# Multi-layer transformer forward pass: three attention types, gated feed-forward blocks, norms

A Trainium2 kernel in raw Bass, and a series of changes to it. Each change is traced through the code, then its result is given.

The residual stream stays in `XT` as eight feature blocks of 512 tokens, and the main matmul operands are split into a high and a low part so that `three` can add three products in PSUM. `build` runs Python generators that queue instructions on five `Eng` lists, while evictions, norms and gate work wait as closures in `later`, from which `pump` emits one step at a time in list order. `Eng.do` returns a `Tok` that counts increments of the engine's semaphore, and `Eng.wait` queues a wait on such a token. `Slots` hands out 34 operand tiles, 9 `FS` slots and 8 PSUM banks, each with the tokens its next user must wait for; `get` calls `wanted()`, which pumps, when none is free.

## The inputs

The reference program's inputs, by name, type and shape:

~~~text
x: float32 [1, 512, 1024]
norm1_g: float32 [1, 1024]
w_in: float32 [1, 1024, 2056]
b_forget: float32 [1, 8]
w_pool: float32 [1, 4, 128, 128]
pool_scale: float32 [1, 512]
w_out: float32 [1, 1024, 1024]
norm2_g: float32 [1, 1024]
w_gate: float32 [1, 1024, 2816]
w_up: float32 [1, 1024, 2816]
w_down: float32 [1, 2816, 1024]
final_g: float32 [1024]
attn_norm_g_2: float32 [2, 1024]
ffn_norm_g_2: float32 [2, 1024]
da_w_qkv_2: float32 [1, 1024, 3072]
da_lam_q1_2: float32 [1, 64]
da_lam_k1_2: float32 [1, 64]
da_lam_q2_2: float32 [1, 64]
da_lam_k2_2: float32 [1, 64]
da_subln_g_2: float32 [1, 128]
da_w_o_2: float32 [1, 1024, 1024]
mla_w_in_2: float32 [1, 1024, 672]
mla_q_norm_g_2: float32 [1, 384]
mla_kv_norm_g_2: float32 [1, 256]
mla_w_uq_2: float32 [1, 384, 1536]
mla_w_ukv_2: float32 [1, 256, 2048]
mla_w_o_2: float32 [1, 1024, 1024]
ffn_w_up_2: float32 [2, 1024, 5632]
ffn_conv_w_2: float32 [2, 3, 5632]
ffn_conv_b_2: float32 [2, 5632]
ffn_w_down_2: float32 [2, 2816, 1024]
final_norm_g_2: float32 [1024]
~~~

## The kernel

This version passes the check below. Parts that the changes do not touch are left out, as marked.

~~~python
from contextlib import ExitStack
import concourse.bass as bass
from concourse import mybir
P = 128
S = 512
D = 1024
NF = 22
SLOT = 1024
FW = 528
EPS = 1e-6
PARTS = (range(0, 4), range(4, 8), range(8, 11))
BIG = float(2.0 ** 100)
F32 = mybir.dt.float32
F32R = mybir.dt.float32r
ALU = mybir.AluOpType
ACT = mybir.ActivationFunctionType
AX = mybir.AxisListType
C_ID, C_MA, C_MC, C_ONE = 0, 128, 256, 384
C_SEL = 512
C_BASE = 520
C_CDA, C_SDA = 522, 554
C_CML, C_SML = 586, 650
C_WF = 714
C_END = 778
V_N1, V_N2, V_FG, V_AN, V_FN, V_PS, V_QN, V_KN, V_SL, V_CV = 0, 8, 16, 24, 40, 56, 60, 63, 65, 66
V_END = 66 + 352
class Tok:
    def __init__(self, sem, val):
        self.sem, self.val = sem, val
class Eng:
    def __init__(self, sem):
        self.sem, self.n, self.q, self.seen = sem, 0, [], {}
    def wait(self, *toks):
        for t in toks:
            if isinstance(t, (list, tuple)):
                self.wait(*t)
            elif t is not None and self.seen.get(id(t.sem), 0) < t.val:
                self.seen[id(t.sem)] = t.val
                self.q.append(("w", t.sem, t.val))
    def do(self, fn, sig=True):
        self.q.append(("i", fn, sig))
        if sig:
            self.n += 1
            return Tok(self.sem, self.n)
        return None
    def run(self, e):
        for it in self.q:
            if it[0] == "w":
                e.wait_ge(it[1], it[2])
            elif it[0] == "d":
                it[1](e).then_inc(it[2], 16)
            elif it[2]:
                it[1](e).then_inc(self.sem, 1)
            else:
                it[1](e)
class Slot:
    def __init__(self, i):
        self.i, self.free, self.ready = i, [], []
class Slots:
    def __init__(self, n, wanted):
        self.fr = [Slot(i) for i in range(n)]
        self.wanted = wanted
    def get(self):
        while not self.fr:
            self.wanted()
        s = self.fr.pop(0)
        s.ready = []
        return s
    def put(self, s, *toks):
        s.free = list(toks)
        self.fr.append(s)
def build(nc, a, out):
    with ExitStack() as ctx:
        def sb(name, shape, dt):
            return ctx.enter_context(nc.sbuf_tensor(name, shape, dt))
        def sem(name):
            return ctx.enter_context(nc.semaphore(name))
        NT, NFS, NB, NRAW, NSP = 34, 9, 8, 2, 3
        XT = sb("XT", [P, 8, S], F32)
        RAW = sb("RAW", [P, NRAW, SLOT], F32)
        WH = sb("WH", [P, NSP, SLOT], F32R)
        WL = sb("WL", [P, NSP, SLOT], F32R)
        CN = sb("CN", [P, C_END], F32)
        RC = sb("RC", [P, 384], F32R)
        VEC = sb("VEC", [P, V_END], F32)
        TOK = sb("TOK", [P, 4, 672], F32)
        FS = sb("FS", [P, NFS, FW], F32)
        R = sb("R", [P, NT, S], F32R)
        KT = sb("KT", [P, 16, S], F32R)
        PT = sb("PT", [P, 2, 20 * P], F32R)
        KPE = sb("KPE", [P, 4, 32], F32)
        SM = sb("SM", [P, 640], F32)
        BK = [ctx.enter_context(nc.psum_tensor(f"bk{i}", [P, S], F32)) for i in range(NB)]
        s_pe, s_dve, s_act, s_pool = sem("s_pe"), sem("s_dve"), sem("s_act"), sem("s_pool")
        s_raw = [sem(f"s_raw{i}") for i in range(NRAW)]
        pe, dve, act, pool, sp = Eng(s_pe), Eng(s_dve), Eng(s_act), Eng(s_pool), Eng(None)
        later = []
        class Group:
            done = turned = False
            gated = True
            tflog = None
        def pump(n=1):
            for _ in range(n):
                if later:
                    later.pop(0)()
        def flush():
            while later:
                later.pop(0)()
        def wanted():
            assert later, "nothing"
            pump()
        def put_off(*lists):
            for n in range(max(len(x) for x in lists)):
                later.extend(x[n] for x in lists if n < len(x))
        tiles, fsl, banks = Slots(NT, wanted), Slots(NFS, wanted), Slots(NB, wanted)
        def dma(eng, dst, src, s, cnt):
            eng.q.append(("d", lambda e: e.dma_start(dst, src), s))
            return Tok(s, cnt + 16)
        smc = [0]
        def small(n):
            smc[0] += n
            return slice(smc[0] - n, smc[0])
        def cp(dst, src, scale=1.0):
            return act.do(lambda e: e.activation(dst, src, ACT.Copy, scale=scale))
        def fn(dst, src, f, scale=1.0, bias=0.0, accum=None):
            return act.do(lambda e: e.activation(dst, src, f, scale=scale, bias=bias, accum_out=accum)
                          if accum is not None else e.activation(dst, src, f, scale=scale, bias=bias))
        def tt(eng, dst, x, y, op):
            return eng.do(lambda e: e.tensor_tensor(dst, x, y, op))
        def ts(eng, dst, x, s1, s2, o0, o1=None):
            if o1 is None:
                return eng.do(lambda e: e.tensor_scalar(dst, x, s1, None, o0))
            return eng.do(lambda e: e.tensor_scalar(dst, x, s1, s2, o0, o1))
        def stt(dst, x, s, y, o0, o1):
            return dve.do(lambda e: e.scalar_tensor_tensor(out=dst, in0=x, scalar=s, in1=y, op0=o0, op1=o1))
        def mset(eng, dst, v):
            return eng.do(lambda e: e.memset(dst, v))
        def mm(dst, l, r, start, stop, sig=False):
            return pe.do(lambda e: e.matmul(dst, l, r, start=start, stop=stop), sig)
        def tr(dst, src, sig=False):
            return pe.do(lambda e: e.transpose(dst, src, CN[:, C_ID:C_ID + P]), sig)
        ones = CN[:, C_ONE:C_ONE + P]
        def col(c):
            return VEC[:, c:c + 1]
        chunks = []
        def chunk(nk, width, *pieces):
            chunks.append((nk, width, pieces))
        def wap(w, r0, nk, c0, cw):
            return w[r0:r0 + nk * P, c0:c0 + cw].rearrange("(t p) c -> p t c", p=P)
# ... lines 150 to 154 left out
        def plan_qk(w, g, qo, ko):
            for k in range(0, 8, 2):
                chunk(2, 512, (0, wap(w, k * P, 2, qo + g * 256, 256)), (256, wap(w, k * P, 2, ko + g * 256, 256)))
# ... lines 158 to 164 left out
        def plan_rows(w, r0, nk):
            for c in (0, 512):
                for k in range(0, nk, 2):
                    chunk(2, 512, (0, wap(w, r0 + k * P, 2, c, 512)))
        def plan_ffn(half, pieces, down):
            for fb in PARTS[half]:
                for k in range(0, 8, 2):
                    chunk(2, 512, *[(256 * n, wap(w, k * P, 2, o + 256 * fb, 256)) for n, (w, o) in enumerate(pieces)])
            plan_rows(down, PARTS[half][0] * 256, 2 * len(PARTS[half]))
# ... lines 174 to 236 left out
        def weights():
            n = at[0]
            at[0] += 1
            while n_split[0] < min(n + NSP, len(chunks)):
                do_split(n_split[0])
                n_split[0] += 1
# ... lines 243 to 246 left out
            return nk, v[0], v[1], n
        def three(dst, lh, ll, rh, rl, first, last, sig):
            mm(dst, lh, rh, first, False)
            mm(dst, lh, rl, False, False)
            return mm(dst, ll, rh, False, last, sig)
        def operand(pair, emit=pe):
            h, l = pair
            while h.ready is None or l.ready is None:
                wanted()
            emit.wait(h.ready, l.ready)
            return h, l
        def take_banks(n):
            while len(banks.fr) <= n:
                wanted()
            return [banks.get() for _ in range(n)]
        def gemm_f(X, nk_total, nm, evict, m0=0, first=False, rate=2):
            bk = take_banks(nm)
            k, done = 0, [None] * nm
            while k < nk_total:
                nk, wh, wl, n = weights()
                for m in range(nm):
                    if k == 0:
                        pe.wait(bk[m].free)
                    for j in range(nk):
                        xh, xl = operand(X[k + j])
                        last = k + j == nk_total - 1
                        done[m] = three(BK[bk[m].i][:, :], wh[:, j, m * P:m * P + P], wl[:, j, m * P:m * P + P],
                                        R[:, xh.i, :], R[:, xl.i, :], k + j == 0, last, j == nk - 1)
                    if m == nm - 1:
                        used[n] = done[m]
                    pump(rate)
                    yield
                k += nk
            if first:
                later[0:0] = [st for m in range(nm) for st in evict(m0 + m, bk[m], done[m])]
            else:
                put_off(*[evict(m0 + m, bk[m], done[m]) for m in range(nm)])
        def gemm_t(X, nk_total, width, evict):
            bk = take_banks(4)
            k, done = 0, [None] * 4
            while k < nk_total:
                nk, wh, wl, n = weights()
                for t in range(4):
                    if k == 0:
                        pe.wait(bk[t].free)
                    for j in range(nk):
                        xh, xl = operand(X[k + j])
                        h, l = R[:, xh.i, t * P:t * P + P], R[:, xl.i, t * P:t * P + P]
                        dst = BK[bk[t].i][:, 0:width]
# ... lines 296 to 298 left out
                    if t == 3:
                        used[n] = done[t]
                    pump(2)
                    yield
                k += nk
            put_off(*[evict(t, bk[t], done[t]) for t in range(4)])
        WAIT = "wait"
        def run(*gens):
            gens = [[g, n, 0] for g, n in gens]
            while gens:
                for gw in sorted(gens, key=lambda x: (x[2] + 1) / x[1]):
                    said = next(gw[0], "end")
                    if said == "end":
                        gens.remove(gw)
                    if said != WAIT:
                        gw[2] += 1
                        break
                else:
                    wanted()
        def put_hl(dst_h, dst_l, src, toks, scale=None, wfree=()):
            act.wait(toks, wfree)
            th = cp(dst_h, src, 1.0 if scale is None else scale)
            dve.wait(toks, th, wfree)
            hb = dst_h.bitcast(F32)
            if scale is None:
                tl = tt(dve, dst_l, src, hb, ALU.subtract)
            else:
                tl = stt(dst_l, src, scale, hb, ALU.mult, ALU.subtract)
            return th, tl
        def rstd(src, n, inv_d, toks):
# ... lines 329 to 331 left out
            t = ts(dve, v, src, inv_d, EPS, ALU.mult, ALU.add)
            first = t
            act.wait(t)
            t = fn(l, v, ACT.Ln)
# ... lines 336 to 344 left out
            t = tt(dve, o, y, c, ALU.mult)
            return o, t, first
        def spread(r, tok):
            dg = fsl.get()
            dve.wait(dg.free, tok)
            for t in range(4):
                td = ts(dve, FS[:, dg.i, t * P:t * P + P], CN[:, C_ID:C_ID + P], r[:, t:t + 1], None, ALU.mult)
# ... lines 352 to 356 left out
            return b, tm
        class Norm:
            def __init__(self, g=0, split=True, cols=None, sq_cols=None, bc=True, inv_d=1.0 / D, scaled=False):
                self.X, self.inv_d, self.bcast, self.scaled = [], inv_d, bc, scaled
                self.cols, self.sq_cols = cols, sq_cols
                self.g, self.split = g, split
                self.n = 0
                self.acc = [None, None]
                if split:
                    for f in range(8):
                        h, l = tiles.get(), tiles.get()
                        h.ready = l.ready = None
                        self.X.append((h, l))
            def feed(self, f):
                src = XT[:, f, :]
                def halves():
                    if self.split:
                        h, l = self.X[f]
                        sc = self.cols[:, f:f + 1] if self.cols is not None else col(self.g + f)
                        th, tl = put_hl(R[:, h.i, :], R[:, l.i, :], src, xt_tok[f], sc, h.free + l.free)
                        h.ready, l.ready = [th], [tl]
                def square(w):
                    def go():
                        sc = 1.0 if w == 0 else self.sq_cols[:, f:f + 1]
                        act.wait(xt_tok[f])
                        s = fsl.get()
                        act.wait(s.free)
                        t = self.rd = fn(FS[:, s.i, 0:S], src, ACT.Square, scale=sc)
                        if self.acc[w] is None:
                            self.acc[w] = (s, t)
                            return
                        a_, last = self.acc[w]
                        pool.wait(last, t)
                        acc = FS[:, a_.i, 0:S]
                        t2 = tt(pool, acc, acc, FS[:, s.i, 0:S], ALU.add)
                        self.acc[w] = (a_, t2)
                        fsl.put(s, t2)
                    return go
                self.n += 1
                st = [halves, square(0)] + ([square(1)] if self.sq_cols is not None else [])
                return st
            def finish(self, delay=8):
                r = self
                def sums():
                    r.bk = banks.get()
                    pe.wait(r.bk.free)
                    for w in range(2 if r.sq_cols is not None else 1):
                        a_, ta = r.acc[w]
                        pe.wait(ta)
# ... lines 406 to 410 left out
                def root():
                    r.r, r.tr, first = rstd(BK[r.bk.i][:, 0:4], 4, r.inv_d, r.tm)
                    if r.sq_cols is None:
                        banks.put(r.bk, first)
                    if r.scaled:
                        r.r8 = SM[:, small(4)]
# ... lines 417 to 453 left out
                st = [nop] * delay + [sums, nop, root]
                if r.sq_cols is not None:
                    st += [root2]
                if r.bcast:
                    st += [diag((lambda: r.r1) if r.sq_cols is not None else (lambda: r.r)), nop, nop, over]
                later.extend(st)
            def free_x(self, *toks):
                for h, l in self.X:
                    tiles.put(h, *toks)
                    tiles.put(l, *toks)
        xt_tok = [[] for _ in range(8)]
        def add_x(nxt=None):
            def ev(m, bk, tok):
                def add():
                    dve.wait(tok, xt_tok[m])
                    t = tt(dve, XT[:, m, :], BK[bk.i][:, :], XT[:, m, :], ALU.add)
                    xt_tok[m] = [t]
                    banks.put(bk, t)
                return [add] + (nxt.feed(m) if nxt else [])
            return ev
        def last_used():
            return used[at[0] - 1]
        def residual(O, nk, nxt=None):
            for c in (0, 1):
                yield from gemm_f(O, nk, 4, add_x(nxt), m0=4 * c, first=not nxt, rate=4 if nk > 4 and c == 0 else 2)
            for h, l in O:
                tiles.put(h, last_used())
                tiles.put(l, last_used())
            if nxt:
                nxt.finish()
        s_x = [sem(f"s_x{i}") for i in range(8)]
        s_id, s_cv, s_cn, s_st, s_tri, s_lm, s_c, s_fin = sem("s_id"), sem("s_cv"), sem("s_cn"), sem("s_st"), sem("s_tri"), sem("s_lm"), sem("s_c"), sem("s_fin")
        s_out = [sem(f"s_out{i}") for i in range(8)]
        x2d = a["x"][0]
        tid = dma(act, CN[:, 0:P], a["cst"][:, 0:P], s_id, 0)
        tx = [[], []]
        xs2 = [fsl.get() for _ in range(4)]
        for t in range(4):
            tx[0].append(dma(sp, TOK[:, t, 0:512], x2d[t * P:t * P + P, 0:512], s_x[t], 0))
        load(0)
        for t in range(4):
            tx[1].append(dma(sp, FS[:, xs2[t].i, 0:512], x2d[t * P:t * P + P, 512:1024], s_x[4 + t], 0))
        load(1)
        stg = [fsl.get() for _ in range(2)]
# ... lines 498 to 527 left out
        N = Norm(g=V_N1, scaled=True)
        def x_in(c, f):
# ... lines 530 to 543 left out
            banks.put(b, tc)
            if c == 1 and f == 3:
                for x in xs2:
                    fsl.put(x, tm)
# ... lines 548 to 563 left out
        for f in range(4):
            N.feed(f)[0]()
        def x_second():
            for f in range(4):
                x_in(1, f)
                N.feed(4 + f)[0]()
                later.extend(N.feed(4 + f)[1:])
                if f == 3:
                    later.append(conv_vectors)
                    N.finish(4)
                yield
        def ready_constants():
            act.wait(tcn, tid)
            trc = cp(RC[:, :], CN[:, 0:384])
            pe.wait(tcn, trc)
            for e in (dve, pool):
                e.wait(tcn, tid)
        later.append(ready_constants)
        for f in range(4):
            later.extend(N.feed(f)[1:])
        def conv_vectors():
            pe.wait(tcv)
            b = banks.get()
            pe.wait(b.free)
            vb = BK[b.i]
            for n in range(4):
                tv = pe.do(lambda e, n=n: e.transpose(vb[:, 88 * n:88 * n + 88], FS[0:88, stg[1].i, n * P:n * P + P],
                                                      CN[0:88, C_ID:C_ID + 88]), n == 3)
            act.wait(tv)
            t = cp(VEC[:, V_CV:V_END], vb[:, 0:352])
            banks.put(b, t)
            fsl.put(stg[1], t)
        nop = lambda: None
        ptfree, pttok = [[], []], [[], []]
        STN = 8
        ST = SM[:, small(STN * 8)]
        kset = [0]
# ... lines 601 to 609 left out
            def down():
                banks.put(box.b, *dst(n, BK[box.b.i], box.tm))
            return [up, down]
        def q_tiles(rows, Q):
            def dst(n, bank, tm):
                h, l = Q[n]
                th, tl = put_hl(R[0:rows, h.i, :], R[0:rows, l.i, :], bank[0:rows, :], [tm], None, h.free + l.free)
                h.ready, l.ready = [th], [tl]
                return th, tl
            return dst
        def k_tiles(base):
            def dst(n, bank, tm):
                res = []
                for x in (0, 1):
                    i = base + (2 * n + x) * 2
# ... lines 625 to 627 left out
                    kready[i], kready[i + 1] = [th], [tl]
                    res += [th, tl]
                return res
            return dst
        def k_tiles96(base):
            def dst(n, bank, tm):
                i = base + 2 * n
                th, tl = put_hl(KT[0:96, i, :], KT[0:96, i + 1, :], bank[0:96, :], [tm], None, kfree[i] + kfree[i + 1])
                kready[i], kready[i + 1] = [th], [tl]
                return th, tl
            return dst
# ... lines 639 to 648 left out
        def attention(groups, kind, lag):
            nh = 2 if kind == "da" else 4
            krows = 96 if kind == "mla" else P
            mask = mac if kind == "fg" else mch
            units = [(G, h, i) for G in groups for h in range(nh) for i in range(4)]
            live = {}
            post = []
            def scores(G, bank, q, kidx, i, ck):
# ... lines 657 to 663 left out
                mm(dst[:, 0:nk], R[0:krows, qh.i, sl], KT[0:krows, kidx + 1, 0:nk], False, False)
                if ck is not None:
                    pe.wait(ck.ready, G.cq.ready)
                    mm(dst[:, 0:nk], R[:, G.cq.i, sl], R[:, ck.i, 0:nk], False, False)
                return mm(dst[:, nk - P:nk], idr, mask, False, True, True)
            def stage1(u):
                G, h, i = units[u]
                nk = (i + 1) * P
                L = live[u] = Group()
# ... lines 673 to 675 left out
                if kind == "fg":
# ... lines 677 to 681 left out
                    ck = G.ckh
                for c in range(2 if kind == "da" else 1):
                    b = banks.get()
                    if kind == "da":
                        q, kidx = G.Q[h], G.kbase + (2 * h + c) * 2
                    elif kind == "fg":
                        q, kidx = G.Q[h // 2], G.kbase + 2 * h
                    else:
# ... lines 690 to 707 left out
            def norm(u):
                G, h, i = units[u]
                nk = (i + 1) * P
                L = live[u]
# ... lines 712 to 729 left out
            def turn(u):
# ... lines 731 to 733 left out
                L = live.pop(u)
# ... lines 735 to 746 left out
            def values(G, h):
# ... lines 748 to 756 left out
                O = BK[b.i]
# ... lines 758 to 803 left out
                else:
# ... lines 805 to 807 left out
                    banks.put(b, th, tl)
                    oh.ready.append(th)
                    ol.ready.append(tl)
                    finished(G, h)
            def finished(G, h):
# ... lines 813 to 815 left out
                for i in range(8):
                    kfree[G.kbase + i] = [Tok(pe.sem, pe.n)]
                for h_, l_ in G.V:
                    tiles.put(h_, Tok(pe.sem, pe.n))
                    tiles.put(l_, Tok(pe.sem, pe.n))
            n = len(units)
            lag_v = lag + 2
            u = 0
            while u < n + lag_v or post:
                if u < n:
                    G = units[u][0]
                    while not (G.turned and G.gated) or (kind == "fg" and not tiles.fr):
                        yield WAIT
                    stage1(u)
                    yield
                v = u - lag_v
                if v >= 0 and v % 4 == 3 and v < n:
                    while len(tiles.fr) < 2:
                        yield WAIT
                    values(*units[v][:2])
                    yield
                elif post:
                    post.pop(0)()
                if 1 <= u < n + 1:
                    norm(u - 1)
# ... lines 841 to 843 left out
                if u >= n:
                    pump()
                u += 1
        def v_tiles():
            return [(tiles.get(), tiles.get()) for _ in range(2)]
# ... lines 849 to 859 left out
        def new_group(G):
            G.kbase = 8 * (kset[0] % 2)
            kset[0] += 1
            G.Q, G.V, G.vready, G.vr, G.O = [], [], None, [], []
        def turned(G):
            def go():
                G.turned = True
            return go
        def qkv_group(G, g, N, kind, last, before=None, between=None):
            new_group(G)
            def ev_qk(t, bk, tm):
                def go():
                    bank = BK[bk.i]
                    act.wait(tm, tokw["free"], N.tr)
                    cp(TOK[:, t, 0:256], bank[:, 0:256], N.r8[:, t:t + 1])
                    G.tt = cp(TOK[:, t, 256:512], bank[:, 256:512], N.r[:, t:t + 1])
                    banks.put(bk, G.tt)
                return [go]
            yield from gemm_t(N.X, 8, 512, ev_qk)
            while (before and not before.done) or len(tiles.fr) < 4:
                yield WAIT
            G.Q = [(tiles.get(), tiles.get()) for _ in range(2)]
            def turn_in():
                if kind == "da":
                    v = TOK[:, :, 0:512].rearrange("p t (h c) -> p t h c", c=64)
                    cs, sn = (CN[:, o:o + 32].rearrange("p (t c) -> p t c", c=8).unsqueeze(2).to_broadcast([P, 4, 8, 8])
                              for o in (C_CDA, C_SDA))
                    t1, t2 = (TOK[:, :, o:o + 64].rearrange("p t (h c) -> p t h c", c=8) for o in (512, 576))
                    G.tq = [rope(v[:, :, :, 0:8], v[:, :, :, 8:16], cs, sn, t1, t2, [G.tt])]
                else:
                    G.tq = [G.tt]
            later.append(turn_in)
            later.extend([nop] * (10 if kind == "da" else 2))
            steps = [turn_heads(0, P, n, lambda: G.tq, q_tiles(P, G.Q)) for n in (0, 1)]
            steps += [turn_heads(256, P, n, lambda: G.tq, k_tiles(G.kbase)) for n in (0, 1)]
            for x in steps:
                later.extend([x[0], nop, x[1], nop])
            later.append(turned(G))
            extra = kind == "fg" and g == 0
            def ev_v(t, bk, tm):
                def go():
                    bank = BK[bk.i]
                    res = list(evict_v(G, t, bank[:, 0:256], tm, N.r, False))
                    if extra:
                        act.wait(tm, res)
                        res.append(cp(G.flog[:, t * 8:t * 8 + 8], bank[:, 256:264], N.r[:, t:t + 1]))
                        if t == 3:
                            G.tflog = res[-1]
                    banks.put(bk, *res)
                return [go]
            if extra:
                G.flog = SM[:, small(32)]
            if between:
                yield from between
            yield from gemm_v(N.X, 8, 264 if extra else 256, ev_v, G, N.X if last else ())
        def gemm_v(X, nk, width, ev, G, spent=(), first=True):
            keep = []
            def hold(t, bk, tm):
                keep.append((t, bk, tm))
                return [nop]
            yield from gemm_t(X, nk, width, hold)
            for h, l in spent:
                tiles.put(h, last_used())
                tiles.put(l, last_used())
            while len(tiles.fr) < 4:
                yield WAIT
            G.V = v_tiles()
            if first:
                later[0:0] = [st for k in keep for st in ev(*k)]
            else:
                put_off(*[ev(*k) for k in keep])
        A0, A1 = Group(), Group()
        A0.gated = False
        run((x_second(), 5), (qkv_group(A0, 0, N, "fg", False), 8))
        FG = Group()
        FG.tri = fsl.get()
# ... lines 936 to 942 left out
        def gate_in():
            dve.wait(A0.tflog, tbf)
            t = tt(dve, v3(z), v3(A0.flog), bfb, ALU.add)
            dve.wait(t)
# ... lines 947 to 951 left out
        def gate_log():
            dve.wait(FG.te)
            FG.tlf = stt(lf, z, 0.0, e1, ALU.min, ALU.subtract)
# ... lines 955 to 976 left out
        def gate_done():
# ... lines 978 to 983 left out
            A0.gated = True
        while A0.tflog is None:
            pump()
        gate_in()
        later[0:0] = [nop, nop, gate_log, nop, nop, gate_sum, nop, nop, gate_rows] + [nop] * 8 + [gate_done]
        PO = []
# ... lines 990 to 1027 left out
        MX = []
        def mix():
            nk, wh, wl, n = weights()
            for m in range(4):
                b = banks.get()
                h, l = operand(PO[m])
                pe.wait(b.free)
                tm = three(BK[b.i][:, :], wh[:, m, :], wl[:, m, :], R[:, h.i, :], R[:, l.i, :], True, True, True)
                used[n] = tm
                tiles.put(h, tm)
                tiles.put(l, tm)
                oh, ol = tiles.get(), tiles.get()
                th, tl = put_hl(R[:, oh.i, :], R[:, ol.i, :], BK[b.i][:, :], [tm], col(V_PS + m), oh.free + ol.free)
                banks.put(b, th, tl)
                oh.ready, ol.ready = [th], [tl]
                MX.append((oh, ol))
                yield
        def pool_part():
            yield from qkv_group(A1, 1, N, "fg", False)
            yield from gemm_f(N.X, 8, 4, ev_pool)
            N.free_x(last_used())
            for _ in range(4):
                h, l = tiles.get(), tiles.get()
                h.ready = l.ready = None
                PO.append((h, l))
            later.append(lambda: fsl.put(N.b, Tok(dve.sem, dve.n)))
            while not A0.done:
                yield WAIT
            yield from residual(A0.O, 2)
            yield from mix()
            yield from residual(MX, 4)
        run((attention([A0, A1], "fg", 2), 72), (pool_part(), 24 + 16 + 8 + 4 + 16))
        fsl.put(FG.ckf, Tok(act.sem, act.n))
        tiles.put(FG.cq, Tok(pe.sem, pe.n))
        flush()
        N = Norm(g=V_N2)
        run((residual(A1.O, 2, N), 1))
        NEXT = []
        def ffn(N, value, nxt):
            for part in range(len(PARTS)):
                Gt = []
                for fb in PARTS[part]:
                    yield from gemm_f(N.X, 8, 4, value(fb, {}, N, Gt))
                if part == len(PARTS) - 1:
                    N.free_x(last_used())
                    later.append(lambda: fsl.put(N.b, Tok(dve.sem, dve.n)))
                    nx = nxt()
                    NEXT[:] = [nx]
                    yield from residual(Gt, len(Gt), nx)
                else:
                    yield from residual(Gt, len(Gt))
        def glu_steps(m, keep, box, Gt):
            if m < 2:
                keep[m] = box
                def go():
                    ap = FS[:, box.s.i, 0:S]
                    act.wait(box.t)
                    box.t = fn(ap, ap, ACT.Silu)
                return [go]
            h, l = tiles.get(), tiles.get()
            h.ready = l.ready = None
            Gt.append((h, l))
            def prod():
                g = keep[m - 2]
                dve.wait(g.t, box.t)
                box.t = tt(dve, FS[:, g.s.i, 0:S], FS[:, g.s.i, 0:S], FS[:, box.s.i, 0:S], ALU.mult)
                fsl.put(box.s, box.t)
            def high():
                act.wait(box.t, h.free, l.free)
                box.th = cp(R[:, h.i, :], FS[:, keep[m - 2].s.i, 0:S])
            def low():
                dve.wait(box.th, h.free, l.free)
                tl = tt(dve, R[:, l.i, :], FS[:, keep[m - 2].s.i, 0:S], R[:, h.i, :].bitcast(F32), ALU.subtract)
                h.ready, l.ready = [box.th], [tl]
                fsl.put(keep[m - 2].s, box.th, tl)
# ... lines 1103 to 1106 left out
                def scaled():
                    box.s = fsl.get()
                    dve.wait(tm, N.tb, box.s.free)
                    box.t = tt(dve, FS[:, box.s.i, 0:S], BK[bk.i][:, :], N.bc, ALU.mult)
                    banks.put(bk, box.t)
                return [scaled] + ([nop] if m > 1 else []) + glu_steps(m, keep, box, Gt)
            return ev
        def value_conv(layer):
            def value(fb, keep, N, Gt):
                def ev(m, bk, tm):
                    ct = V_CV + layer * 176 + (0 if m < 2 else 22) + 2 * fb + m % 2
                    box = Group()
                    def scaled():
                        box.u, box.s = fsl.get(), fsl.get()
                        dve.wait(tm, N.tb, box.u.free)
                        box.t = tt(dve, FS[:, box.u.i, 0:S], BK[bk.i][:, :], N.bc, ALU.mult)
                        banks.put(bk, box.t)
                    def tap2():
                        act.wait(box.t, box.s.free)
                        box.t = fn(FS[:, box.s.i, 0:S], FS[:, box.u.i, 0:S], ACT.Identity, scale=col(ct + 88),
                                   bias=col(ct + 132))
                    def tap1():
                        dve.wait(box.t)
                        s = box.s.i
                        box.t = stt(FS[:, s, 1:S], FS[:, box.u.i, 0:S - 1], col(ct + 44), FS[:, s, 1:S], ALU.mult, ALU.add)
                    def tap0():
                        dve.wait(box.t)
                        s = box.s.i
                        box.t = stt(FS[:, s, 2:S], FS[:, box.u.i, 0:S - 2], col(ct), FS[:, s, 2:S], ALU.mult, ALU.add)
                        fsl.put(box.u, box.t)
                    return [scaled, tap2, tap1, tap0] + ([nop] if m > 1 else []) + glu_steps(m, keep, box, Gt)
                return ev
            return value
# ... lines 1140 to 1142 left out
        act.wait(tfg)
        run((ffn(N, value_plain, lambda: Norm(cols=fgg, sq_cols=VEC[:, V_FG:V_FG + 8])), 1))
        N = NEXT[0]
        def settle(f):
            def go():
                dve.wait(N.tb, N.rd, xt_tok[f])
                xt_tok[f] = [stt(XT[:, f, :], XT[:, f, :], col(V_FG + f), N.bc, ALU.mult, ALU.mult)]
                if f == 7:
                    fsl.put(N.b, xt_tok[f][0])
# ... lines 1152 to 1160 left out
        def lam_sums():
# ... lines 1162 to 1172 left out
            dve.wait(t)
            tnl = ts(dve, ls[:, 3:4], ls[:, 2:3], -0.2, None, ALU.add)
            tsg = ts(dve, subg, col(V_SL), 0.8, None, ALU.mult)
            act.wait(tsg)
            dve.wait(tnl)
        later.append(lam_sums)
        Gs = [Group() for _ in range(4)]
        for G in Gs:
            G.nlam, G.subg = ls[:, 3:4], subg
        def seq_da():
            for g in range(1, 4):
                yield from qkv_group(Gs[g], g, N, "da", g == 3, Gs[g - 2] if g > 1 else None,
                                     residual(Gs[0].O, 2) if g == 2 else None)
            for g in (1, 2):
                while not Gs[g].done:
                    yield WAIT
                yield from residual(Gs[g].O, 2)
        run((qkv_group(Gs[0], 0, N, "da", False), 1))
        run((attention(Gs, "da", 3), 72), (seq_da(), 96))
        N2 = Norm(g=V_FN)
        run((residual(Gs[3].O, 2, N2), 1))
        run((ffn(N2, value_conv(0), lambda: Norm(g=V_AN + 8, bc=False)), 1))
        NM = NEXT[0]
        def ev_lat(c0, w):
            def ev(t, bk, tm):
                def go():
                    act.wait(tm, tokw["free"], NM.tr)
                    NM.tl = cp(TOK[:, t, c0:c0 + w], BK[bk.i][:, 0:w], NM.r[:, t:t + 1])
                    banks.put(bk, NM.tl)
                return [go]
            return ev
        ssq = SM[:, small(8)]
        CX = [(tiles.get(), tiles.get()) for _ in range(5)]
        for h, l in CX:
            h.ready = l.ready = None
        lat = Group()
        def turn_lat(f):
            box = Group()
            def up():
                box.b = banks.get()
                pe.wait(box.b.free, NM.tl)
                for t in range(4):
                    box.tm = tr(BK[box.b.i][:, t * P:t * P + P], TOK[:, t, f * P:f * P + P], t == 3)
                lat.tm = box.tm
# ... lines 1217 to 1223 left out
        def sq_lat(c0, w, o):
# ... lines 1225 to 1231 left out
            return go
        run((gemm_t(NM.X, 8, 512, ev_lat(0, 512)), 1))
        for f in range(4):
            later.extend([nop] + turn_lat(f))
        run((gemm_t(NM.X, 8, 160, ev_lat(512, 160)), 1))
        NM.free_x(last_used())
        later.extend(turn_lat(4))
# ... lines 1239 to 1256 left out
        later.extend([kpe_in, sq_lat(0, 384, 0), sq_lat(384, 256, 4), roots])
        flush()
        Gs = [Group() for _ in range(4)]
        def mla_group(G, g, before=None):
            new_group(G)
            def ev_q(t, bk, tm):
                def go():
                    act.wait(tm, tokw["free"])
                    G.tt = cp(TOK[:, t, 0:384], BK[bk.i][:, 0:384], rqs[:, t:t + 1])
                    banks.put(bk, G.tt)
                return [go]
            yield from gemm_t(CX[0:3], 3, 384, ev_q)
            while len(tiles.fr) < 8:
                yield WAIT
            G.Q = [(tiles.get(), tiles.get()) for _ in range(4)]
            v = TOK[:, :, 0:384].rearrange("p t (h c) -> p t h c", c=96)
            cs, sn = (CN[:, o:o + 64].rearrange("p (t c) -> p t c", c=16).unsqueeze(2).to_broadcast([P, 4, 4, 16])
                      for o in (C_CML, C_SML))
            t1, t2 = (TOK[:, :, o:o + 64].rearrange("p t (h c) -> p t h c", c=16) for o in (384, 448))
            def turn_in():
                G.tq = [rope(v[:, :, :, 64:80], v[:, :, :, 80:96], cs, sn, t1, t2, [G.tt])]
            later.extend([turn_in] + [nop] * 8)
            for n in range(4):
                later.extend(turn_heads(0, 96, n, lambda: G.tq, q_tiles(96, G.Q)))
            def ev_kv(t, bk, tm):
                bv = BK[bk.i][:, :].rearrange("p (h c) -> p h c", c=128)
                def keys():
                    act.wait(tm, tokw["free"])
                    tv_ = TOK[:, t, 0:384].rearrange("p (h c) -> p h c", c=96)
                    G.tt = cp(tv_[:, :, 0:64], bv[:, :, 0:64], lat.rkv[:, t:t + 1])
                    if t == 3:
                        pool.wait(tokw["free"], lat.tkpe)
                        for h in range(4):
                            G.tk = pool.do(lambda e, h=h: e.tensor_copy(TOK[:, :, h * 96 + 64:h * 96 + 96],
                                                                        KPE[:, :, :]))
                def vals():
                    banks.put(bk, G.tt, *evict_v(G, t, bv[:, :, 64:128], tm, lat.rkv, True))
                return [keys, vals]
            while before and not before.done:
                yield WAIT
            if g == 2:
                yield from residual(before.O, 2)
            yield from gemm_v(CX[3:5], 2, 512, ev_kv, G, CX if g == 3 else (), False)
            later.append(nop)
            for n in range(4):
                later.extend(turn_heads(0, 96, n, lambda: [G.tk, G.tt], k_tiles96(G.kbase)))
            later.append(turned(G))
            yield
        def seq_mla():
            for g in range(1, 4):
                yield from mla_group(Gs[g], g, Gs[g - 2] if g > 1 else None)
            for g in (1, 2):
                while not Gs[g].done:
                    yield WAIT
                yield from residual(Gs[g].O, 2)
        run((mla_group(Gs[0], 0), 1))
        run((attention(Gs, "mla", 4), 144), (seq_mla(), 60))
        N4 = Norm(g=V_FN + 8)
        run((residual(Gs[3].O, 2, N4), 1))
        run((ffn(N4, value_conv(1), lambda: Norm(split=False, bc=False)), 1))
        assert at[0] == len(chunks)
        NL = NEXT[0]
        gb = [fsl.get(), fsl.get()]
        sp.wait(gb[0].free, gb[1].free)
        for c in (0, 1):
            tgb = dma(sp, FS[:, gb[c].i, 0:S], a["final_norm_g_2"][512 * c:512 * c + 512].partition_broadcast(P), s_fin, 16 * c)
        outs = []
        dve.wait(tgb)
        flush()
        dve.wait(NL.tr)
        for t in range(4):
            for c in (0, 1):
                b = banks.get()
                pe.wait(b.free, [xt_tok[4 * c + f] for f in range(4)])
                for f in range(4):
# ... lines 1332 to 1337 left out
                td = dma(sp, out[0, t * P:t * P + P, 512 * c:512 * c + 512], FS[:, o.i, 0:S], s_out[2 * t + c], 0)
                outs.append(td)
                fsl.put(o, td)
        sp.wait(outs)
        block = ctx.enter_context(nc.Block())
        @block.sync
        def _(e):
            sp.run(e)
        @block.tensor
        def _(e):
            pe.run(e)
        @block.vector
        def _(e):
            dve.run(e)
        @block.scalar
        def _(e):
            act.run(e)
        @block.gpsimd
        def _(e):
            pool.run(e)
_INS = ["x", "norm1_g", "w_in", "b_forget", "w_pool", "pool_scale", "w_out", "norm2_g", "w_gate", "w_up", "w_down",
        "final_g", "attn_norm_g_2", "ffn_norm_g_2", "da_w_qkv_2", "da_lam_q1_2", "da_lam_k1_2", "da_lam_q2_2",
# ... lines 1360 to 1385 left out
def kernel(**inputs):
    import numpy as _np
    import concourse.bacc as _bacc
    from concourse import mybir as _mybir
    from concourse.bass_utils import run_bass_kernel_spmd as _run
    nc = _bacc.Bacc("TRN2", target_bir_lowering=False, num_devices=1)
    arrays, args = {}, {}
    consts = shape_constants()
    for name in _INS + ["cst", "tri"]:
        a = consts[name] if name in consts else _np.ascontiguousarray(inputs[name])
        arrays[f"in_{name}_dram"] = a
        args[name] = nc.dram_tensor(f"in_{name}_dram", a.shape, _mybir.dt.from_np(a.dtype), kind="ExternalInput").ap()
    out = nc.dram_tensor("out_0_dram", (1, 512, 1024), _mybir.dt.float32, kind="ExternalOutput").ap()
# ... lines 1399 to 1402 left out
~~~

## The check

Each version is built for the chip and then run in the instruction-level simulator with its race detector on. The run must end, and the outputs must be finite and agree with the reference within bounds. A version can fail by a data race (a PSUM bank conflict among them), a semaphore race, a deadlock, NaN or inf, wrong values, a read of memory that it has not written, or a refusal by the build. The simulator fills memory that was never written with NaN and refuses most reads of bytes that still belong to an earlier tile.

## Change 1, to the kernel above

~~~diff
--- before.py
+++ after.py
@@ -903,8 +903,7 @@
                     if extra:
                         act.wait(tm, res)
                         res.append(cp(G.flog[:, t * 8:t * 8 + 8], bank[:, 256:264], N.r[:, t:t + 1]))
-                        if t == 3:
-                            G.tflog = res[-1]
+                        G.tflog = res[-1]
                     banks.put(bk, *res)
                 return [go]
             if extra:
~~~

The change sets `G.tflog` after every token block's copy into `G.flog`, instead of only after the block with `t == 3`. Two things are to be checked: whether the loop `while A0.tflog is None` ends only after all four copies into `G.flog` have been emitted, and whether the token that `gate_in` waits on covers every column of `A0.flog` it reads.

`ev_v` returns one `go` per token block, and `gemm_v` puts the four at the front of `later` in the order t = 0 to 3. Each copies eight columns, `G.flog[:, t * 8:t * 8 + 8]`, on the Scalar engine. `pump()` emits one step, and `while A0.tflog is None` tests the token after each. With the assignment made for every block, the token exists once the `t == 0` step is out, so the loop ends with the steps for t = 1, 2 and 3 still in `later`.

`gate_in()` then queues `tt(dve, v3(z), v3(A0.flog), bfb, ALU.add)` behind `dve.wait(A0.tflog, tbf)`. `G.flog` is `SM[:, small(32)]`, 32 columns, and the token counts only as far as the copy of columns 0 to 7. The other three copies are not in `act.q` yet, and the next statement inserts the gate steps ahead of them.

`small` only advances, so columns 8 to 31 are fresh and no printed line fills them earlier. The Trainium skill's architecture page says engines synchronise only through semaphores, so nothing holds the Vector add back until the other 24 columns of `A0.flog` in `SM` are written.

Verdict: it reads memory that it has not written, or goes out of bounds.

Result: the version read memory that it had not written, or went out of bounds.

~~~text
RuntimeError: Attempt to read data for sbuf tensor SM (id: 19) accessed memory that's partially uninitialized
~~~

## Change 2, to the kernel above

~~~diff
--- before.py
+++ after.py
@@ -274,7 +274,7 @@
                                         R[:, xh.i, :], R[:, xl.i, :], k + j == 0, last, j == nk - 1)
                     if m == nm - 1:
                         used[n] = done[m]
-                    pump(rate)
+                    pump(2)
                     yield
                 k += nk
             if first:
@@ -475,7 +475,7 @@
             return used[at[0] - 1]
         def residual(O, nk, nxt=None):
             for c in (0, 1):
-                yield from gemm_f(O, nk, 4, add_x(nxt), m0=4 * c, first=not nxt, rate=4 if nk > 4 and c == 0 else 2)
+                yield from gemm_f(O, nk, 4, add_x(nxt), m0=4 * c, first=not nxt)
             for h, l in O:
                 tiles.put(h, last_used())
                 tiles.put(l, last_used())
~~~

The change makes `gemm_f` always call `pump(2)`, so `residual` no longer drains `later` at rate 4 in its first half when `nk > 4`. Two things are to be checked: whether `operand` and `take_banks` still force out every pending step before its result is needed, and whether steps calling `fsl.get()` find a slot without `wanted()` running dependent steps out of order.

`rate=4` applied only for `nk > 4` and `c == 0`. That is the feed-forward down projection, where `len(Gt)` is 8, 8 and 6. `operand` does not count pumps: it calls `wanted()` while a tile's `ready` is `None`, and for `Gt` tiles only `low` sets it, together with the tokens that `pe.wait` takes. `X[nk - 1]` belongs to the last feature block, so its `low` and every step ahead of it are emitted before the first matmul that reads it. `take_banks(4)` likewise pumps until five of eight banks are free, and each `scaled` returns one.

`put_off` and `append` add at the end of `later`, and all pumping takes from its front. The `FS` gets and puts printed for this phase sit in those steps, so their sequence is the same at either rate. The steps inserted at the front, `add`, use a bank and `XT` but no `FS` slot.

In `value_conv`, four `scaled` steps take two slots each, 8, and `N.b` is the ninth of `NFS` = 9, so none starts `wanted()` inside itself. Later reuse still waits on the tokens stored in `free`.

Verdict: it passes the check.

Result: the version passed the check.

## Change 3, to the kernel above

~~~diff
--- before.py
+++ after.py
@@ -579,7 +579,7 @@
             for e in (dve, pool):
                 e.wait(tcn, tid)
         later.append(ready_constants)
-        for f in range(4):
+        for f in range(8):
             later.extend(N.feed(f)[1:])
         def conv_vectors():
             pe.wait(tcv)
~~~

The change makes the loop after `ready_constants` queue the square steps of `N.feed(f)` for all eight feature blocks instead of the first four. Two things are to be checked: whether each block's square enters `N.acc[0]` exactly once, given what `x_second` queues, and whether `XT[:, f, :]` is written and `xt_tok[f]` set before each square step for blocks 4 to 7 is emitted.

`N.feed(f)[1:]` is `square(0)`, since `N` has no `sq_cols`. The loop now queues it for f = 0 to 7, and `x_second` still does `later.extend(N.feed(4 + f)[1:])` for blocks 4 to 7. Twelve squares would enter `N.acc[0]`, with four blocks counted twice. That gives a wrong mean square, but it would show only when the outputs are compared.

Blocks 4 to 7 come from `x_in(1, f)` inside `x_second`, and `xt_tok` starts as empty lists. `run` gives weights 5 and 8, and picks the smallest (count + 1) / weight. The order is one `qkv_group` turn, `x_in(1, 0)`, two turns, `x_in(1, 1)`, one turn, `x_in(1, 2)`. Each of those turns is a `gemm_t` step with `pump(2)`.

Counting from `ready_constants`, four turns emit eight steps: it and the squares of blocks 0 to 6. The square of block 6 is thus emitted before `x_in(1, 2)`. Its `act.wait(xt_tok[f])` gets an empty list and queues no wait, so the Scalar engine reads `XT[:, 6, :]` with nothing written there. This read stops the run before the doubled sum matters.

Verdict: it reads memory that it has not written, or goes out of bounds.

Result: the version read memory that it had not written, or went out of bounds.

~~~text
RuntimeError: Attempt to read data for sbuf tensor XT (id: 6) accessed memory that's uninitialized
~~~
